# A change to a kernel

A Trainium2 kernel in raw Bass. Each change is traced through the code before it is run; then its result is given, and at the end why.

## The inputs

From the reference program:

~~~python
D_MODEL = 1024
BATCH = 1
SEQ = 256
DEPTH = 2
HEAD_DIM = 64
ATTN_SCALE = HEAD_DIM ** -0.5
ROPE_THETA = 10000.0
RMS_EPS = 1e-5
NEG_INF = -1e30
BAND_BLOCK = 128
SWA_Q_HEADS = 6
SWA_KV_HEADS = 2
SWA_GROUP = SWA_Q_HEADS // SWA_KV_HEADS
SWA_WINDOW = 128
MOBA_HEADS = 4
MOBA_BLOCK = 256
MOBA_TOPK = 3
MOBA_Q_CHUNK = 64
DIL_HEADS = 6
DIL_PATTERNS = ((128, 1), (512, 4), (2048, 16))
N_BRANCHES = 3
WIDTH_A = SWA_Q_HEADS * HEAD_DIM
KV_A = SWA_KV_HEADS * HEAD_DIM
WIDTH_B = MOBA_HEADS * HEAD_DIM
WIDTH_C = DIL_HEADS * HEAD_DIM
_IN_SIZES = (WIDTH_A, KV_A, KV_A, WIDTH_B, WIDTH_B, WIDTH_B,
             WIDTH_C, WIDTH_C, WIDTH_C, N_BRANCHES * D_MODEL)
IN_COLS = sum(_IN_SIZES)
SPLIT_POINTS = tuple(int(s) for s in np.cumsum(_IN_SIZES)[:-1])
D_FF_DENSE = 2816
N_EXPERTS = 8
TOP_K = 2
D_FF_EXPERT = 3584
N_DENSE = (DEPTH + 1) // 2
N_MOE = DEPTH // 2
kernel_name = 'hybrid_swa_moba_dilated_moe_trunk'
_drawn_inputs = setup_inputs
def setup_inputs(seed: int = 0) -> dict:
    key = jax.random.key(seed)
    ks = jax.random.split(key, 18)
    def dense(k, shape, fan_in):
        return jax.random.normal(k, shape, jnp.float32) * fan_in ** -0.5
    def gain(k, shape):
        return 1.0 + 0.02 * jax.random.normal(k, shape, jnp.float32)
    return {
        'x': jax.random.normal(ks[0], (BATCH, SEQ, D_MODEL), jnp.float32),
        'norm_mix': gain(ks[1], (DEPTH, D_MODEL)),
        'w_in': dense(ks[2], (DEPTH, D_MODEL, IN_COLS), D_MODEL),
        'attn_sinks': 0.5 * jax.random.normal(ks[3], (DEPTH, SWA_Q_HEADS), jnp.float32),
        'w_br_a': dense(ks[4], (DEPTH, WIDTH_A, D_MODEL), WIDTH_A),
        'w_br_b': dense(ks[5], (DEPTH, WIDTH_B, D_MODEL), WIDTH_B),
        'w_br_c': dense(ks[6], (DEPTH, WIDTH_C, D_MODEL), WIDTH_C),
        'w_out': dense(ks[7], (DEPTH, D_MODEL, D_MODEL), D_MODEL),
        'norm_ffn': gain(ks[8], (DEPTH, D_MODEL)),
        'w_ff_gate': dense(ks[9], (N_DENSE, D_MODEL, D_FF_DENSE), D_MODEL),
        'w_ff_up': dense(ks[10], (N_DENSE, D_MODEL, D_FF_DENSE), D_MODEL),
        'w_ff_down': dense(ks[11], (N_DENSE, D_FF_DENSE, D_MODEL), D_FF_DENSE),
        'w_router': dense(ks[12], (N_MOE, D_MODEL, N_EXPERTS), D_MODEL),
        'w_moe_gate': dense(ks[13], (N_MOE, N_EXPERTS, D_MODEL, D_FF_EXPERT), D_MODEL),
        'w_moe_up': dense(ks[14], (N_MOE, N_EXPERTS, D_MODEL, D_FF_EXPERT), D_MODEL),
        'w_moe_down': dense(ks[15], (N_MOE, N_EXPERTS, D_FF_EXPERT, D_MODEL), D_FF_EXPERT),
        'norm_final': gain(ks[16], (D_MODEL,)),
    }
def setup_inputs(seed=0):
    import zlib
    import numpy as np
    out = dict(_drawn_inputs(seed))
    spreads = {}
    factors = {'norm_mix': 3.13, 'attn_sinks': 4.887, 'norm_final': 8.177, 'norm_ffn': 3.176}
    for name, (base, spread) in spreads.items():
        noise = np.random.default_rng([zlib.crc32(name.encode()), seed]).standard_normal(out[name].shape)
        drawn = base * np.exp(spread * noise) if base else spread * noise
        out[name] = __import__('jax').numpy.asarray(drawn.astype(out[name].dtype))
    for name, factor in factors.items():
        out[name] = (out[name] * factor).astype(out[name].dtype)
    return out
~~~

## The kernel

This version passes the check below. Parts that the changes do not touch are left out, as marked.

~~~python
from contextlib import ExitStack
import numpy as np
import concourse.bass as bass
from concourse import mybir
P = 128
F32 = mybir.dt.float32
F32R = mybir.dt.float32r
I32 = mybir.dt.int32
ALU = mybir.AluOpType
ACT = mybir.ActivationFunctionType
AX = mybir.AxisListType.X
T, D = 256, 1024
TB, KT = T // P, D // P
DEPTH = 2
DH = 64
# ... lines 16 to 18 left out
FF_DENSE, FF_EXPERT, N_EXP = 2816, 3584, 8
COL = 512
FG = 256
UNIT = 4 * COL
RAW, SPLIT = 6, 3
HEADS = {"A": 6, "B": 4, "C": 6}
KV = {"A": 2, "B": 4, "C": 6}
QKV_COLS = sum(HEADS[b] + 2 * KV[b] for b in "ABC") * DH
QK_LEN = sum(HEADS[b] + KV[b] for b in "ABC") * DH
V_LEN = sum(KV[b] for b in "ABC") * DH
QK_AT, V_AT, O_AT, IN_AT = {}, {}, {}, {}
# ... lines 30 to 36 left out
IN_CG = (QKV_COLS + 3 * D) // COL
QKV_CG = QKV_COLS // COL
U_IN, U_BR, U_OUT = 0, 2 * IN_CG, 2 * IN_CG + 4
MIX_UNITS = U_OUT + 4
DENSE_G, EXPERT_G = FF_DENSE // FG, FF_EXPERT // FG
DENSE_UNITS, ITEM_UNITS = 3 * DENSE_G, 3 * EXPERT_G
MOE_U0 = 2 * MIX_UNITS + DENSE_UNITS
OVER = 3
ITEMS = N_EXP + OVER
TAIL = ITEM_UNITS - 4
QKT_BLOCKS = QK_LEN // (2 * DH)
# ... lines 48 to 53 stand in the diff
ATT_SLOT = 14
ROPE_SLOT = {3: "A", 6: "B", 10: "C"}
def head_place(b, h):
    if b == "A":
        return h % 3, h // 3, 3, h // 3, V_AT[b] + (h // 3) * DH
# ... lines 59 to 64 left out
        for a, n, what, to in ((IN_AT[b], nqk, "qk", QK_AT[b]), (IN_AT[b] + nqk, nv, "v", V_AT[b])):
# ... lines 66 to 71 left out
def bass_trunk(nc, x, norm_mix, w_in, attn_sinks, w_br, w_out, norm_ffn, w_ff_gate, w_ff_up, w_ff_down,
               w_router, w_moe_gate, w_moe_up, w_moe_down, norm_final, c_ident, c_masks, c_rope, c_route, out):
    ctx = ExitStack()
    with ctx:
        def sb(name, shape, dt=F32):
            return ctx.enter_context(nc.sbuf_tensor(name, shape, dt))
        def sem(name):
            return ctx.enter_context(nc.semaphore(name))
        bank = [ctx.enter_context(nc.psum_tensor(f"bank{i}", [P, COL], F32)) for i in range(8)]
# ... lines 81 to 83 left out
        xs = sb("xs", [P, TB, D])
        t_hi = sb("t_hi", [P, KT, T], F32R)
        t_lo = sb("t_lo", [P, KT, T], F32R)
        gates = sb("gates", [P, TB, 3 * D])
# ... lines 88 to 92 left out
        o_tok = h_tok
# ... lines 94 to 105 left out
        xg_hi = sb("xg_hi", [P, KT, P], F32R)
        xg_lo = sb("xg_lo", [P, KT, P], F32R)
# ... lines 108 to 121 left out
        r_log, r_eq, r_l2, r_first, r_second, r_sel, r_w, r_rank, r_slot, r_t = (table(TB, N_EXP) for _ in range(10))
        r_m1, r_m2, r_c, r_e, r_den, r_w1, r_w2 = (table(TB) for _ in range(7))
        r_over, r_cum, r_hot = (table(N_EXP) for _ in range(3))
        r_meta = table(4)
        item_slot, item_w = table(TB, ITEMS), table(TB, ITEMS)
        meta = sb("meta", [1, 4], I32)
        ident = sb("ident", [P, P])
        mask = sb("mask", [P, 3, T])
# ... lines 130 to 144 stand in the diff
        s_gain = sem("s_gain")
        s_route = sem("s_route")
        s_raw = [sem(f"s_raw{i}") for i in range(RAW)]
        s_hi = sem("s_hi")
        s_lo = sem("s_lo")
        s_used = sem("s_used")
# ... lines 151 to 157 left out
        s_trh = sem("s_trh")
        s_trl = sem("s_trl")
        s_evac = sem("s_evac")
# ... lines 161 to 165 left out
        s_sm = sem("s_sm")
# ... lines 167 to 171 left out
        s_o = sem("s_o")
        s_gate = sem("s_gate")
        s_mg = sem("s_mg")
        s_xs = sem("s_xs")
# ... lines 176 to 180 left out
        s_rw = sem("s_rw")
# ... lines 182 to 193 left out
        s_gal = sem("s_gal")
# ... lines 195 to 198 left out
        s_yl = sem("s_yl")
        s_cmb = sem("s_cmb")
        s_dh = sem("s_dh")
# ... lines 202 to 209 stand in the diff
        def unit0(l):
            return l * (MIX_UNITS + DENSE_UNITS)
        def moe_unit(i, j):
            return i * ITEM_UNITS + (MOE_U0 + j)
        def moe_turn(i, j):
            return i * (ITEM_UNITS // RAW) + raw_turn(MOE_U0 + j)
        def ff0(i):
            return i * EXPERT_G + DENSE_G
        def xs_before(n):
            return 4 * n
        def xs_before_item(i):
            return i * 4 + 12
        @block.sync
# ... lines 223 to 231 stand in the diff
                    if k == 0 and turn_value is not None:
                        sp.wait_ge(s_lo, turn_value)
                    sp.dma_start(to, src).then_inc(s_raw[slot], 16)
            def square(w, kh, cg):
                def parts(dst):
                    v = dst.rearrange("p (k c) -> p k c", k=4)
                    rows = w.rearrange("(k p) c -> p k c", p=P)
                    return [(v[:, q:q + 2, :], rows[:, 4 * kh + q:4 * kh + q + 2, cg * COL:(cg + 1) * COL]) for q in (0, 2)]
                return parts
            def gate_up(wg, wu, kh, g):
                def parts(dst):
# ... lines 243 to 246 left out
            def down(wd, g):
                def parts(dst):
# ... lines 249 to 251 left out
            def static(u, parts):
                fill(u, u - RAW + 1 if u >= RAW else None, parts)
            def mixer_stream(l):
                u = unit0(l)
                for cg in range(IN_CG):
                    if l == 0 and cg == 2:
                        for to, src in ((rope[:], c_rope), (mask[:], c_masks),
# ... lines 259 to 261 left out
                            sp.dma_start(to, src).then_inc(s_const, 16)
# ... lines 263 to 306 left out
            sp.wait_ge(s_meta, 1)
# ... lines 308 to 312 left out
            for t in range(TB):
                sp.wait_ge(s_y, t + 1)
                sp.dma_start(out[0, t * P:(t + 1) * P, :], h_tok[:, t, :]).then_inc(s_out, 16)
            sp.wait_ge(s_out, 16 * TB)
        @block.gpsimd
        def _(pool):
            def row(a, n):
                return a.rearrange("(o c) -> o c", o=1).broadcast_to([P, n])
            for n, g in ((1, norm_ffn[0]), (2, norm_mix[1]), (3, norm_ffn[1]), (4, norm_final)):
                pool.wait_ge(s_xg, 4 * n)
                if n % 2:
                    pool.wait_ge(s_o, NSTEP * (n + 1) // 2)
# ... lines 325 to 328 left out
        def _(pe):
            def product(to, l_hi, l_lo, r_hi, r_lo, first, last):
                pe.matmul(to, l_hi, r_hi, start=first, stop=False)
                pe.matmul(to, l_hi, r_lo, start=False, stop=False)
                return pe.matmul(to, l_lo, r_hi, start=False, stop=last)
# ... lines 334 to 336 left out
            def square(u, kh, banks, after_half=None):
                pe.wait_ge(s_lo, u + 1)
                for t, to in enumerate(banks):
                    for k in range(4):
                        kt = 4 * kh + k
                        last = product(to[:], t_hi[:, kt, t * P:(t + 1) * P], t_lo[:, kt, t * P:(t + 1) * P],
                                       *tile(u, k), kt == 0, kt == KT - 1)
                    if t == TB - 1:
                        last.then_inc(s_used, 1)
                    if after_half:
                        after_half(t)
            def transpose_act(call, half, src):
                for b in (2 * half, 2 * half + 1):
                    for k in range(2):
                        for t in range(TB):
                            last = pe.transpose(tr_bank(call, b)[:, (2 * k + t) * P:(2 * k + t + 1) * P],
                                                src[:, t, (2 * b + k) * P:(2 * b + k + 1) * P], ident[:])
                    last.then_inc(s_tr, 1)
            def transpose_stream(n):
                for half in range(2):
                    pe.wait_ge(s_xg, 4 * n + 2 * half + 2)
                    transpose_act(norm_call(n), half, h_tok)
                pe.wait_ge(s_trl, 4 * norm_call(n) + 2)
# ... lines 360 to 377 left out
            def scores(l, k):
# ... lines 379 to 382 left out
                if k >= 2:
                    pe.wait_ge(s_sm, NSTEP * l + k - 1)
                places = [(j, *head_place(br, h)[:4]) for j, h in enumerate(heads)]
                for n_issued, (j, qb, qh, kb, kh) in enumerate(sorted(places, key=lambda p: p[2])):
# ... lines 387 to 389 left out
                    half = qh
# ... lines 391 to 393 left out
            def prob_transpose(l, k):
                _, t, heads = STEPS[k]
                pe.wait_ge(s_p, NSTEP * l + k + 1)
                if k:
                    pe.wait_ge(s_ptc, NSTEP * l + k)
# ... lines 399 to 401 left out
            def weigh_values(l, k):
                br, t, heads = STEPS[k]
                pe.wait_ge(s_ptc, NSTEP * l + k + 1)
                if k:
                    pe.wait_ge(s_o, NSTEP * l + k)
# ... lines 407 to 413 left out
            def attention_round(l, r):
                if r < NSTEP:
                    scores(l, r)
                if 0 <= r - LAG_PV < NSTEP:
                    weigh_values(l, r - LAG_PV)
                if 0 <= r - LAG_PT < NSTEP:
                    prob_transpose(l, r - LAG_PT)
            def mixer(l):
# ... lines 422 to 425 left out
                for j in range(2 * IN_CG):
                    cg = j // 2
                    if j == 1:
# ... lines 429 to 442 stand in the diff
                    ch, kh = j // 2, j % 2
# ... lines 444 to 450 stand in the diff
                            pe.wait_ge(s_mg, 4 * l + 1 + t)
                        for kt in range(4 * kh, 4 * kh + 4):
                            br = next(b for b in range(3) if kt < bounds[b + 1])
# ... lines 454 to 468 stand in the diff
                    for k in range(4):
                        kt = 4 * kh + k
                        last = product(bank[2 * par + t if tbs > 1 else par][:], l_hi[:, kt, t * P:(t + 1) * P],
                                       l_lo[:, kt, t * P:(t + 1) * P], *tile(u, k), kt == 0, kt == KT - 1)
                last.then_inc(s_used, 1)
# ... lines 474 to 480 left out
            def down(u, par, tbs, acc, ready_a, ready, first, last_group, halves=False):
                pe.wait_ge(s_atl, ready_a)
                pe.wait_ge(s_lo, ready)
                for ch in range(2):
                    for t in range(tbs):
                        for f in range(2):
                            a = (tbs * f + t) * P
                            last = product(acc(t, ch)[:], aT_hi[:, par, a:a + P], aT_lo[:, par, a:a + P],
                                           *tile(u, 2 * f + ch), first and f == 0, last_group and f == 1)
                    if halves and ch == 0:
                        last.then_inc(s_dh, 1)
                last.then_inc(s_used, 1)
# ... lines 493 to 499 stand in the diff
                if k:
                    down(u + 2, 1 - par, tbs, acc, done, uval + 3, first, False)
            mixer(0)
            transpose_stream(1)
            def acc2(t, ch):
# ... lines 505 to 511 stand in the diff
                    group(n + 3 * q, pair * RAW + (n + 3 * q), (3 + q) % 2, TB, acc2, t_hi, t_lo, pair * 2 + (3 + q), 1, False)
            n += 3 * (DENSE_G - 3)
            act_transpose((DENSE_G - 1) % 2, TB, DENSE_G)
# ... lines 515 to 527 stand in the diff
            E = N_EXP
            pe.matmul(bank[7][:, 0:E], c_before, r_sel[:, 0, :], start=True, stop=True)
            pe.matmul(bank[7][:, E:2 * E], c_ones, r_sel[:, 0, :], start=True, stop=False)
            pe.matmul(bank[7][:, E:2 * E], c_before, r_sel[:, 1, :], start=False, stop=True)
            pe.matmul(bank[7][:, 2 * E:3 * E], c_ones, r_sel[:, 0, :], start=True, stop=False)
            pe.matmul(bank[7][:, 2 * E:3 * E], c_ones, r_sel[:, 1, :], start=False, stop=True).then_inc(s_rank, 1)
            pe.wait_ge(s_htl, TB)
            def acc1(t, ch):
                return bank[2 + ch]
            def gather(i):
                pe.wait_ge(s_pick, i + 1)
                for b in range(2):
                    for j in range(4):
                        d = 4 * b + j
                        to = bank[4 + b][:, j * P:(j + 1) * P]
                        for t in range(TB):
                            pe.matmul(to, htok_hi[:, t, d * P:(d + 1) * P], pick[:, t, :], start=t == 0, stop=False)
# ... lines 545 to 552 stand in the diff
                first_group(i, 0)
            def middle(i):
                group(MOE_U0 + 2, moe_unit(i, 2), 1, 1, acc1, xg_hi, xg_lo, ff0(i) + 1, 1, True)
                pe.wait_ge(s_xs, xs_before_item(i))
# ... lines 557 to 595 left out
        def _(act):
            def split(u, turns, used):
                act.wait_ge(s_raw[u % RAW], turns)
                if used is not None:
                    act.wait_ge(s_used, used)
                act.copy(w_hi[:, u % SPLIT, :], raw_ring[:, u % RAW, :]).then_inc(s_hi, 1)
# ... lines 602 to 612 stand in the diff
                                       accum_out=ssq[:, ch, t:t + 1]).then_inc(s_ssq, 1)
                act.wait_ge(s_var, n + 1)
                act.activation(std[:], var[:], ACT.Sqrt).then_inc(s_std, 1)
            def round_transposed(call, half):
                for b in (2 * half, 2 * half + 1):
                    act.wait_ge(s_tr, 4 * call + b + 1)
                    act.copy(t_hi[:, 2 * b:2 * b + 2, :].rearrange("p k t -> p (k t)"), tr_bank(call, b)[:]).then_inc(s_trh, 1)
            def project_copy(l, cg, used):
                act.wait_ge(s_used, used)
                if cg == 0:
                    act.wait_ge(s_rstd, 2 * l + 1)
                for t in range(TB):
                    src, scale = bank[(2 * cg + t) % 4], rstd[:, t:t + 1]
# ... lines 626 to 640 left out
                    last.then_inc(s_evac, 1)
            def qk_copy(l, b):
                act.wait_ge(s_qkt, QKT_BANKS * l + b + 1)
                act.copy(qkT[:, 2 * b:2 * b + 2, :].rearrange("p k t -> p (k t)"), bank[4 + b % 4][:]).then_inc(s_qkc, 1)
            def exponentials(l, k):
                br, t, heads = STEPS[k]
                n = (t + 1) * P
                act.wait_ge(s_nm, NSTEP * l + k + 1)
# ... lines 649 to 655 left out
            def prob_copy(l, k):
                _, t, heads = STEPS[k]
                n = len(heads) * (t + 1) * P
                act.wait_ge(s_pt, NSTEP * l + k + 1)
                if k:
                    act.wait_ge(s_pv, NSTEP * l + k)
# ... lines 662 to 669 stand in the diff
                        for r in (2 * (j - ATT_SLOT), 2 * (j - ATT_SLOT) + 1):
                            if r < NSTEP:
# ... lines 672 to 695 stand in the diff
                    scale = rstd[:, t:t + 1] if tbs > 1 else 1.0
                    last = act.activation(sil[:, par, t, :], bank[2 * par + t if tbs > 1 else par][:, 0:FG], ACT.Silu,
                                          scale=scale)
                last.then_inc(s_sil, 1)
            def round_act(par, tbs, ready):
                n = 2 * tbs * P
                act.wait_ge(s_at, ready)
                act.copy(aT_hi[:, par, 0:n], bank[2 * par if tbs > 1 else par][:, 0:n]).then_inc(s_ath, 1)
            def turn(split_at, k, par, tbs, uval, done, last=False):
                if k:
                    round_act(1 - par, tbs, done)
                split_at(3)
                silu(par, tbs, uval + 2)
                if not last:
# ... lines 710 to 722 stand in the diff
            for g in range(3):
                turn(lambda j: static(n + j), g, g % 2, TB, n, g)
                n += 3 if g else 2
            with act.Fori(0, (DENSE_G - 3) // 2) as pair:
                for q in range(2):
                    v = n + 3 * q
                    turn(lambda j: split(v + j, pair * 32 + 32 * raw_turn(v + j), pair * RAW + (v + j - SPLIT + 1)),
                         1, (3 + q) % 2, TB, pair * RAW + v, pair * 2 + (3 + q))
# ... lines 731 to 739 stand in the diff
            for t in range(TB):
# ... lines 741 to 746 stand in the diff
                    turns, used = pair * 32 + turns, pair * RAW + used
                split(MOE_U0 + j, turns, used)
            def round_gathered(i):
                for b in range(2):
                    act.wait_ge(s_ga, i * 2 + (b + 1))
                    act.copy(xg_hi[:, 4 * b:4 * b + 4, :].rearrange("p k t -> p (k t)"), bank[4 + b][:]).then_inc(s_gah, 1)
# ... lines 753 to 758 left out
            def middle(i):
                turn(lambda j: split_at(i, 2 + j), 1, 1, 1, moe_unit(i, 2), ff0(i) + 1)
                act.wait_ge(s_bk, i + 1)
                act.copy(back_hi[:], bank[4][:, 0:T]).then_inc(s_bkh, 1)
# ... lines 763 to 768 left out
            def round_output(i):
                act.wait_ge(s_used, moe_unit(i, ITEM_UNITS))
                for ch in range(2):
                    act.copy(y_hi[:, ch * COL:(ch + 1) * COL], bank[2 + ch][:]).then_inc(s_yh, 1)
# ... lines 773 to 793 left out
            act.wait_ge(s_xs, xs_before_item(items))
            for t in range(TB):
                act.activation(squares[:, t * D:(t + 1) * D], xs[:, t, :], ACT.Square, accum_out=ssq[:, 0, t:t + 1]).then_inc(s_ssq, 1)
# ... lines 797 to 799 left out
        def _(dve):
            steps = [0]
            def link(ins):
                steps[0] += 1
                ins.then_inc(s_dve, 1)
                dve.wait_ge(s_dve, steps[0])
# ... lines 806 to 809 left out
            def split(u, rounded):
                dve.wait_ge(s_hi, rounded)
                s = u % SPLIT
                dve.tensor_tensor(w_lo[:, s, :], raw_ring[:, u % RAW, :], w_hi[:, s, :].bitcast(F32),
                                  ALU.subtract).then_inc(s_lo, 1)
            def static(u):
                split(u, u + 1)
            def norm(n):
                dve.wait_ge(s_ssq, 4 * n + 4)
                link(dve.tensor_tensor(ssum[:], ssq[:, 0, :], ssq[:, 1, :], ALU.add))
                dve.tensor_scalar(var[:], ssum[:], 1.0 / D, EPS, ALU.mult, ALU.add).then_inc(s_var, 1)
                dve.wait_ge(s_std, n + 1)
                dve.reciprocal(rstd[:], std[:]).then_inc(s_rstd, 1)
# ... lines 823 to 830 stand in the diff
            def split_transposed(call, half):
                for b in (2 * half, 2 * half + 1):
                    dve.wait_ge(s_trh, 4 * call + b + 1)
                    to = slice(2 * b, 2 * b + 2)
# ... lines 835 to 840 stand in the diff
                heads = HEADS[br] + KV[br]
                n = 8 if heads == 8 else heads // 2
                half = DH // 2
                for t in range(TB):
                    for a in range(QK_AT[br], QK_AT[br] + heads * DH, n * DH):
# ... lines 846 to 853 left out
            def mask_and_max(l, k):
                br, t, heads = STEPS[k]
                nh, n, b = len(heads), (t + 1) * P, k % 4
                dve.wait_ge(s_sc, NSTEP * l + k + 1)
                if k >= 3:
                    dve.wait_ge(s_pt, NSTEP * l + k - 2)
# ... lines 860 to 863 left out
                last.then_inc(s_sm, 1)
                dve.wait_ge(s_sm, NSTEP * l + k + 1)
# ... lines 866 to 869 left out
                dve.tensor_scalar(nmx[:, b, 0:nh], mx[:, b, 0:nh], -1.0, None, ALU.mult).then_inc(s_nm, 1)
            def reciprocals(l, k):
                br, t, heads = STEPS[k]
                nh, b = len(heads), k % 4
                dve.wait_ge(s_p, NSTEP * l + k + 1)
                if k >= 4:
                    dve.wait_ge(s_o, NSTEP * l + k - 3)
# ... lines 877 to 879 left out
            def outputs(l, k):
                br, t, heads = STEPS[k]
                nh, b = len(heads), k % 4
                dve.wait_ge(s_pv, NSTEP * l + k + 1)
                a = O_AT[br] + heads[0] * DH
                dve.tensor_tensor(o_tok[:, t, a:a + nh * DH].rearrange("p (h c) -> p h c", h=nh),
                                  bank[7][:, 0:nh * DH].rearrange("p (h c) -> p h c", h=nh),
                                  each(rden[:, b, 0:nh], DH), ALU.mult).then_inc(s_o, 1)
            def merge(l, ch, t):
                dve.wait_ge(s_gate, 4 * l + 2 * ch + t + 1)
                g = [gates[:, t, b * D + ch * COL:b * D + (ch + 1) * COL] for b in range(3)]
                for b in range(3):
                    last = dve.tensor_tensor(g[b], g[b], bank[(6 * ch + 3 * t + b) % 8][:], ALU.mult)
                link(last)
                link(dve.tensor_tensor(g[0], g[0], g[1], ALU.add))
                dve.tensor_tensor(g[0], g[0], g[2], ALU.add).then_inc(s_mg, 1)
            def add_to_stream(t, ch, src):
                a = xs[:, t, ch * COL:(ch + 1) * COL]
# ... lines 898 to 905 stand in the diff
                        apply_rope(l, ROPE_SLOT[j])
                    if j >= ATT_SLOT:
                        for r in (2 * (j - ATT_SLOT), 2 * (j - ATT_SLOT) + 1):
                            if r < NSTEP:
                                mask_and_max(l, r)
                            if 0 <= r - LAG_PT < NSTEP:
# ... lines 912 to 940 stand in the diff
                    to, s, up = act_tok[:, par, t, :], sil[:, par, t, :], bank[2 * par + t if tbs > 1 else par][:, FG:2 * FG]
                    if tbs > 1:
                        last = dve.scalar_tensor_tensor(out=to, in0=up, scalar=rstd[:, t:t + 1], in1=s, op0=ALU.mult, op1=ALU.mult)
                    else:
                        last = dve.tensor_tensor(to, s, up, ALU.mult)
                last.then_inc(s_act, 1)
            def split_act(par, tbs, ready):
                n = 2 * tbs * P
                dve.wait_ge(s_ath, ready)
                dve.tensor_tensor(aT_lo[:, par, 0:n], bank[2 * par if tbs > 1 else par][:, 0:n],
                                  aT_hi[:, par, 0:n].bitcast(F32), ALU.subtract).then_inc(s_atl, 1)
            def turn(split_at, k, par, tbs, done, last=False):
                if k:
                    split_act(1 - par, tbs, done)
                split_at(3)
                times_up(par, tbs, done + 1)
                if not last:
# ... lines 958 to 975 stand in the diff
                n += 3 if g else 2
            with dve.Fori(0, (DENSE_G - 3) // 2) as pair:
                for q in range(2):
# ... lines 979 to 982 left out
            for ch in range(2):
                dve.wait_ge(*((s_used, n + 1) if ch else (s_dh, 1)))
# ... lines 985 to 1001 stand in the diff
                link(dve.tensor_tensor(r_t, r_eq, over(c_desc, TB), ALU.mult))
                link(dve.tensor_reduce(r_den, r_t, AX, ALU.max))
                link(dve.tensor_tensor(chosen, r_t, each(r_den, E), ALU.is_equal))
                if src is r_log:
                    link(dve.scalar_tensor_tensor(out=r_l2, in0=r_first, scalar=-3e38, in1=r_log, op0=ALU.mult, op1=ALU.add))
            dve.tensor_tensor(r_sel, r_first, r_second, ALU.add).then_inc(s_sel, 1)
            dve.tensor_tensor(r_c, r_m2, r_m1, ALU.subtract).then_inc(s_rexpin, 1)
            for t in range(TB):
                dve.wait_ge(s_hth, t + 1)
                dve.scalar_tensor_tensor(out=htok_lo[:, t, :], in0=h_tok[:, t, :], scalar=rstd[:, t:t + 1],
                                         in1=htok_hi[:, t, :].bitcast(F32), op0=ALU.mult, op1=ALU.subtract).then_inc(s_htl, 1)
# ... lines 1013 to 1018 stand in the diff
                link(dve.tensor_scalar(r_den, r_e, 1.0, None, ALU.add))
                link(dve.reciprocal(r_w1, r_den))
                link(dve.tensor_tensor(r_w2, r_e, r_w1, ALU.mult))
                dve.tensor_tensor(r_first, r_first, each(r_w1, E), ALU.mult)
                link(dve.tensor_tensor(r_second, r_second, each(r_w2, E), ALU.mult))
# ... lines 1024 to 1031 stand in the diff
                    link(dve.scalar_tensor_tensor(out=r_hot, in0=r_cum, scalar=float(j + 1), in1=r_over,
                                                  op0=ALU.is_equal, op1=ALU.mult))
                    for src, to in ((r_slot, item_slot), (r_w, item_w)):
                        link(dve.tensor_tensor(r_t, src, over(r_hot, TB), ALU.mult))
                        link(dve.tensor_reduce(to[:, :, E + j], r_t, AX, ALU.add))
                    link(dve.tensor_tensor(r_hot, r_hot, c_expert, ALU.mult))
                    link(dve.tensor_reduce(r_meta[:, 1 + j:2 + j], r_hot, AX, ALU.add))
                dve.tensor_copy(meta[:], r_meta[0:1, :]).then_inc(s_meta, 1)
# ... lines 1040 to 1051 left out
            def split_gathered(i):
                for b in range(2):
                    dve.wait_ge(s_gah, i * 2 + (b + 1))
                    to = slice(4 * b, 4 * b + 4)
                    dve.tensor_tensor(xg_lo[:, to, :].rearrange("p k t -> p (k t)"), bank[4 + b][:],
                                      xg_hi[:, to, :].bitcast(F32).rearrange("p k t -> p (k t)"),
                                      ALU.subtract).then_inc(s_gal, 1)
            def head(i):
                pick_tokens(i)
                if isinstance(i, int):
# ... lines 1062 to 1068 stand in the diff
                        split_at(i, j)
                    split_gathered(i)
                turn(lambda j: split_at(i, j), 0, 0, 1, ff0(i))
            def middle(i):
                turn(lambda j: split_at(i, 2 + j), 1, 1, 1, ff0(i) + 1)
                dve.wait_ge(s_bkh, i + 1)
                dve.tensor_tensor(back_lo[:], bank[4][:, 0:T], back_hi[:].bitcast(F32), ALU.subtract).then_inc(s_bkl, 1)
# ... lines 1076 to 1081 left out
            def split_output(i):
                for ch in range(2):
                    dve.wait_ge(s_yh, i * 2 + (ch + 1))
                    a = slice(ch * COL, (ch + 1) * COL)
                    dve.tensor_tensor(y_lo[:, a], bank[2 + ch][:], y_hi[:, a].bitcast(F32), ALU.subtract).then_inc(s_yl, 1)
# ... lines 1087 to 1092 left out
            with dve.Fori(0, N_EXP - 1) as i:
# ... lines 1094 to 1098 left out
                split_gathered(i + 1)
                split_act(1, 1, ff0(i + 1))
                split_output(i)
# ... lines 1102 to 1107 stand in the diff
            add_output(N_EXP - 1)
            dve.wait_ge(s_meta, 1)
            items = dve.value_load(meta[0:1, 0:1], min_val=N_EXP, max_val=ITEMS)
# ... lines 1111 to 1118 left out
            dve.tensor_scalar(var[:], ssq[:, 0, :], 1.0 / D, EPS, ALU.mult, ALU.add).then_inc(s_var, 1)
            dve.wait_ge(s_std, 5)
            dve.reciprocal(rstd[:], std[:]).then_inc(s_rstd, 1)
            dve.wait_ge(s_rstd, 5)
            dve.wait_ge(s_gain, 16 * 4)
            for t in range(TB):
                dve.scalar_tensor_tensor(out=h_tok[:, t, :], in0=xs[:, t, :], scalar=rstd[:, t:t + 1], in1=gain[:],
                                         op0=ALU.mult, op1=ALU.mult).then_inc(s_y, 1)
# ... lines 1127 to 1142 left out
    before = (k[:, None] < k[None, :])
# ... lines 1144 to 1146 left out
    return (np.eye(P, dtype=f), np.ascontiguousarray(masks.astype(f)), np.ascontiguousarray(tables.astype(f)),
            np.ascontiguousarray(route.astype(f)))
# ... lines 1149 to 1170 left out
~~~

## The check

Each version is built for the chip and then run in the instruction-level simulator with its race detector on. The run must end, and the outputs must be finite and agree with the reference within bounds. A version can fail by a data race, a semaphore race, a deadlock, NaN or inf, wrong values, a read of memory that it has not written, or a refusal by the build. The simulator fills memory that was never written with NaN and refuses most reads of bytes that still belong to an earlier tile.

## Change 1, to the kernel above

~~~diff
--- before.py
+++ after.py
@@ -48,6 +48,7 @@
 QKT_BANKS = QKT_BLOCKS // 2
 STEPS = [(b, 0, list(range(i, min(i + 4, HEADS[b])))) for b in "ABC" for i in range(0, HEADS[b], 4)]
 STEPS += [(b, 1, [i, i + 1]) for b in "ABC" for i in range(0, HEADS[b], 2)]
+FIRST_HALF_STEPS = 1 + max(k for k, (b, _, hs) in enumerate(STEPS) if O_AT[b] + hs[0] * DH < COL)
 LAG_PT, LAG_PV = 2, 3
 NSTEP = len(STEPS)
 QKT_SLOT = {9: (0, 2), 11: (2, 4), 13: (4, 7)}
@@ -130,15 +131,15 @@
         rope = sb("rope", [P, TB, 2, DH])
         sinks = sb("sinks", [P, DEPTH, HEADS["A"]])
         router = sb("router", [P, KT, N_EXP])
-        router_hi = sb("router_hi", [P, KT, N_EXP], F32R)
-        router_lo = sb("router_lo", [P, KT, N_EXP], F32R)
+        router_parts = sb("router_parts", [P, KT, 2 * N_EXP], F32R)
+        router_hi, router_lo = router_parts[:, :, 0:N_EXP], router_parts[:, :, N_EXP:2 * N_EXP]
         route = val[:, :, :].rearrange("p t c -> p (t c)")[:, 0:3 * P + 2 * N_EXP]
         c_before, c_ones, c_slot = route[:, 0:P], route[:, P:2 * P], route[:, 2 * P:3 * P]
         c_desc, c_expert = route[:, 3 * P:3 * P + N_EXP], route[:, 3 * P + N_EXP:3 * P + 2 * N_EXP]
         ssq = sb("ssq", [P, 2, TB])
         ssum, var, std, rstd = (sb(n, [P, TB]) for n in ("ssum", "var", "std", "rstd"))
         mx, nmx, den, sink_d, sink_e, rden = (sb(n, [P, 4, 4]) for n in ("mx", "nmx", "den", "sink_d", "sink_e", "rden"))
-        s_x = sem("s_x")
+        s_x = [sem(f"s_x{ch}") for ch in range(2)]
         s_ident = sem("s_ident")
         s_const = sem("s_const")
         s_gain0 = sem("s_gain0")
@@ -202,8 +203,8 @@
         s_dve = sem("s_dve")
         s_out = sem("s_out")
         def tr_bank(call, b):
-            return bank[(4, 5, 6, 7)[b] if call % 4 == 1 else (4, 5, 2, 3)[b]]
-        out_bank = [[bank[6], bank[7]], [bank[0], bank[1]]]
+            return bank[((4, 5, 2, 3), (4, 5, 6, 7), (4, 5, 2, 3), (0, 1, 2, 3))[call % 4][b]]
+        out_bank = [[bank[4], bank[5]], [bank[6], bank[7]]]
         def norm_call(n):
             return 4 * (n // 2) + 3 * (n % 2)
         block = ctx.enter_context(nc.Block())
@@ -223,9 +224,13 @@
         def _(sp):
             def row(a, n):
                 return a.rearrange("(o c) -> o c", o=1).broadcast_to([P, n])
-            sp.dma_start(xs[:], x[0].rearrange("(t p) c -> p t c", p=P)).then_inc(s_x, 16)
+            def load_x(ch):
+                a = slice(ch * COL, (ch + 1) * COL)
+                sp.dma_start(xs[:, :, a], x[0].rearrange("(t p) c -> p t c", p=P)[:, :, a]).then_inc(s_x[ch], 16)
+            load_x(0)
             sp.dma_start(gain, row(norm_mix[0], D)).then_inc(s_gain0, 16)
             sp.dma_start(ident[:], c_ident).then_inc(s_ident, 16)
+            load_x(1)
             def fill(u, turn_value, parts):
                 slot = u % RAW
                 for k, (to, src) in enumerate(parts(raw_ring[:, slot, :])):
@@ -429,14 +434,18 @@
                         pe.wait_ge(s_trl, 16 * l + 4)
                     if j % 2 == 0 and cg >= 2:
                         pe.wait_ge(s_evac, 2 * IN_CG * l + 2 * (cg - 2) + 2)
-                    after = (lambda t: attention_round(l, 2 * (j - ATT_SLOT) + t)) if j >= ATT_SLOT else None
+                    def after(t):
+                        if j >= ATT_SLOT:
+                            attention_round(l, 2 * (j - ATT_SLOT) + t)
+                        if j == 2 * IN_CG - 1 and t == 0:
+                            pe.wait_ge(s_o, NSTEP * l + FIRST_HALF_STEPS)
+                            pe.wait_ge(s_sm, NSTEP * (l + 1))
+                            transpose_act(4 * l + 1, 0, o_tok)
                     square(u + j, j % 2, [bank[(2 * cg + t) % 4] for t in range(TB)], after)
                     if j in QKT_SLOT:
                         for b in range(*QKT_SLOT[j]):
                             qk_bank(l, b)
                 pe.wait_ge(s_o, NSTEP * (l + 1))
-                pe.wait_ge(s_evac, 2 * IN_CG * (l + 1))
-                transpose_act(4 * l + 1, 0, o_tok)
                 transpose_act(4 * l + 1, 1, o_tok)
                 bounds = (0, 3, 5, 8)
                 for j in range(4):
@@ -444,7 +453,9 @@
                     if j < 2:
                         pe.wait_ge(s_trl, 16 * l + 4 + 2 * kh + 2)
                     pe.wait_ge(s_lo, u + U_BR + j + 1)
-                    for t in range(TB):
+                    for t in ((1, 0) if j == 0 else (0, 1)):
+                        if j == 0:
+                            pe.wait_ge(s_evac, 2 * IN_CG * (l + 1) - (2 if t else 0))
                         if ch and t == 1 and kh == 0:
                             pe.wait_ge(s_mg, 4 * l + 1)
                         if ch and kh == 1:
@@ -454,15 +465,21 @@
                             last = product(bank[(6 * ch + 3 * t + br) % 8][:], t_hi[:, kt, t * P:(t + 1) * P],
                                            t_lo[:, kt, t * P:(t + 1) * P], *tile(u + U_BR + j, kt % 4),
                                            kt == bounds[br], kt == bounds[br + 1] - 1)
+                        if j == 3 and t == 0:
+                            pe.wait_ge(s_mg, 4 * l + 2)
+                            transpose_act(4 * l + 2, 0, gates)
                     last.then_inc(s_used, 1)
-                for kh in range(2):
-                    pe.wait_ge(s_mg, 4 * l + 2 * kh + 2)
-                    transpose_act(4 * l + 2, kh, gates)
-                    pe.wait_ge(s_trl, 16 * l + 8 + 2 * kh + 2)
-                    for ch in range(2):
-                        if kh == 0:
-                            pe.wait_ge(s_mg, 4 * l + 3 + ch)
-                        square(u + U_OUT + 2 * kh + ch, kh, out_bank[ch])
+                pe.wait_ge(s_trl, 16 * l + 8 + 2)
+                square(u + U_OUT, 0, out_bank[0])
+                pe.wait_ge(s_mg, 4 * l + 3)
+                def second_half(t):
+                    if t == 0:
+                        pe.wait_ge(s_mg, 4 * l + 4)
+                        transpose_act(4 * l + 2, 1, gates)
+                square(u + U_OUT + 1, 0, out_bank[1], second_half)
+                pe.wait_ge(s_trl, 16 * l + 8 + 4)
+                for ch in range(2):
+                    square(u + U_OUT + 2 + ch, 1, out_bank[ch])
             def gate_up(u, kh, par, tbs, l_hi, l_lo, ready):
                 pe.wait_ge(s_lo, ready)
                 for t in range(tbs):
@@ -493,7 +510,7 @@
             def group(u, uval, par, tbs, acc, l_hi, l_lo, done, k, first, parts=None):
                 gate_up(u, 0, par, tbs, l_hi, l_lo, uval + 1)
                 if parts is not None:
-                    pe.wait_ge(s_trl, parts)
+                    pe.wait_ge(*parts)
                 if k:
                     act_transpose(1 - par, tbs, done)
                 gate_up(u + 1, 1, par, tbs, l_hi, l_lo, uval + 2)
@@ -505,7 +522,7 @@
                 return bank[4 + 2 * ch + t]
             n = MIX_UNITS
             for g in range(3):
-                group(n, n, g % 2, TB, acc2, t_hi, t_lo, g, g, g == 1, 4 * 3 + 4 if g == 0 else None)
+                group(n, n, g % 2, TB, acc2, t_hi, t_lo, g, g, g == 1, (s_trl, 4 * 3 + 4) if g == 0 else None)
                 n += 3 if g else 2
             with pe.Fori(0, (DENSE_G - 3) // 2) as pair:
                 for q in range(2):
@@ -515,13 +532,14 @@
             down(n, (DENSE_G - 1) % 2, TB, acc2, DENSE_G, n + 1, False, True, halves=True)
             mixer(1)
             transpose_stream(3)
-            pe.wait_ge(s_trl, 4 * 7 + 4)
             pe.wait_ge(s_rw, 2)
-            for t in range(TB):
-                for kt in range(KT):
-                    last = product(bank[0][:, t * N_EXP:(t + 1) * N_EXP], t_hi[:, kt, t * P:(t + 1) * P],
-                                   t_lo[:, kt, t * P:(t + 1) * P], router_hi[:, kt, :], router_lo[:, kt, :],
-                                   kt == 0, kt == KT - 1)
+            for kt in range(KT):
+                if kt == KT // 2:
+                    pe.wait_ge(s_trl, 4 * 7 + 4)
+                for t in range(TB):
+                    to = bank[0][:, 2 * t * N_EXP:2 * (t + 1) * N_EXP]
+                    pe.matmul(to, t_hi[:, kt, t * P:(t + 1) * P], router_parts[:, kt, :], start=kt == 0, stop=False)
+                    last = pe.matmul(to, t_lo[:, kt, t * P:(t + 1) * P], router_parts[:, kt, :], start=False, stop=kt == KT - 1)
             last.then_inc(s_log, 1)
             pe.wait_ge(s_sel, 1)
             pe.wait_ge(s_route, 16)
@@ -545,8 +563,8 @@
                             last = pe.matmul(to, htok_lo[:, t, d * P:(d + 1) * P], pick[:, t, :], start=False, stop=t == 1)
                     last.then_inc(s_ga, 1)
             def first_group(i, j):
-                pe.wait_ge(s_gal, i * 2 + 2)
-                group(MOE_U0 + j, moe_unit(i, 0), 0, 1, acc1, xg_hi, xg_lo, ff0(i), 0, False)
+                pe.wait_ge(s_gal, i * 2 + 1)
+                group(MOE_U0 + j, moe_unit(i, 0), 0, 1, acc1, xg_hi, xg_lo, ff0(i), 0, False, (s_gal, i * 2 + 2))
             def head(i):
                 pe.wait_ge(s_xs, xs_before_item(i))
                 gather(i)
@@ -602,11 +620,8 @@
             def static(u):
                 split(u, 32 * raw_turn(u), u - SPLIT + 1 if u >= SPLIT else None)
             def norm(n):
-                if n == 0:
-                    act.wait_ge(s_x, 16)
                 for ch in range(2):
-                    if n:
-                        act.wait_ge(s_xs, xs_before(n) - 2 + 2 * ch)
+                    act.wait_ge(*((s_xs, xs_before(n) - 2 + 2 * ch) if n else (s_x[ch], 16)))
                     for t in range(TB):
                         a = (2 * ch + t) * COL
                         act.activation(squares[:, a:a + COL], xs[:, t, ch * COL:(ch + 1) * COL], ACT.Square,
@@ -662,8 +677,6 @@
                 act.copy(probT[:, 0:n], bank[6][:, 0:n]).then_inc(s_ptc, 1)
             def mixer(l):
                 u = unit0(l)
-                for half in range(2):
-                    round_transposed(4 * l, half)
                 norm(2 * l)
                 for j in range(2 * IN_CG):
                     if j >= ATT_SLOT:
@@ -672,24 +685,28 @@
                                 exponentials(l, r)
                             if 0 <= r - LAG_PT < NSTEP:
                                 prob_copy(l, r - LAG_PT)
+                    if j == 2 * IN_CG - 1:
+                        round_transposed(4 * l + 1, 0)
                     if j % 2 == 1:
                         project_copy(l, j // 2, u + j + 1)
                     if j in QKT_SLOT:
                         for b in range(*QKT_SLOT[j]):
                             qk_copy(l, b)
+                    if j == 2 * IN_CG - 1:
+                        round_transposed(4 * l + 1, 1)
                     static(u + j + SPLIT)
-                for half in range(2):
-                    round_transposed(4 * l + 1, half)
                 for ch in range(2):
                     for t in range(TB):
                         g = gates[:, t, :].rearrange("p (b c) -> p b c", b=3)[:, :, ch * COL:(ch + 1) * COL]
                         act.activation(g, g, ACT.Sigmoid).then_inc(s_gate, 1)
-                for j in range(U_BR, U_OUT):
+                for j in range(U_BR, MIX_UNITS):
+                    if j == U_BR + 3:
+                        round_transposed(4 * l + 2, 0)
+                    if j == U_OUT + 1:
+                        round_transposed(4 * l + 2, 1)
                     static(u + j + SPLIT)
                 for half in range(2):
-                    round_transposed(4 * l + 2, half)
-                    for j in (2 * half, 2 * half + 1):
-                        static(u + U_OUT + j + SPLIT)
+                    round_transposed(4 * l + 3, half)
             def silu(par, tbs, used):
                 act.wait_ge(s_used, used)
                 for t in range(tbs):
@@ -710,13 +727,14 @@
                     split_at(4)
                     if k:
                         split_at(5)
-            for u in range(SPLIT):
-                static(u)
+            round_transposed(0, 0)
+            static(0)
+            round_transposed(0, 1)
+            static(1)
+            static(2)
             mixer(0)
             act.wait_ge(s_const, 64)
-            act.copy(router_hi[:], router[:]).then_inc(s_rw, 1)
-            for half in range(2):
-                round_transposed(3, half)
+            act.copy(router_hi, router[:]).then_inc(s_rw, 1)
             norm(1)
             act.wait_ge(s_rstd, 2)
             n = MIX_UNITS
@@ -731,9 +749,9 @@
             n += 3 * (DENSE_G - 3)
             round_act((DENSE_G - 1) % 2, TB, DENSE_G)
             static(n + SPLIT)
+            for half in range(2):
+                round_transposed(4, half)
             mixer(1)
-            for half in range(2):
-                round_transposed(7, half)
             norm(3)
             act.wait_ge(s_log, 1)
             act.wait_ge(s_rstd, 4)
@@ -741,6 +759,7 @@
                 act.activation(htok_hi[:, t, :], h_tok[:, t, :], ACT.Copy, scale=rstd[:, t:t + 1]).then_inc(s_hth, 1)
             act.wait_ge(s_rexpin, 1)
             act.activation(r_e, r_c, ACT.Exp).then_inc(s_rexp, 1)
+            act.activation(nmx[:, 0, 0:1], mx[:, 0, 0:1], ACT.Silu)
             def split_at(i, j, pair=None):
                 turns, used = moe_turn(i, j) * 32, moe_unit(i, j - SPLIT + 1)
                 if pair is not None:
@@ -823,8 +842,7 @@
             def times_gain(n, ch):
                 if ch == 0:
                     dve.wait_ge(*((s_gain, 16 * n) if n else (s_gain0, 16)))
-                if n:
-                    dve.wait_ge(s_xs, 4 * n - 2 + 2 * ch)
+                dve.wait_ge(*((s_xs, 4 * n - 2 + 2 * ch) if n else (s_x[ch], 16)))
                 a = slice(ch * COL, (ch + 1) * COL)
                 for t in range(TB):
                     dve.tensor_tensor(h_tok[:, t, a], xs[:, t, a], gain[:, a], ALU.mult).then_inc(s_xg, 1)
@@ -835,6 +853,12 @@
                     dve.tensor_tensor(t_lo[:, to, :].rearrange("p k t -> p (k t)"), tr_bank(call, b)[:],
                                       t_hi[:, to, :].bitcast(F32).rearrange("p k t -> p (k t)"),
                                       ALU.subtract).then_inc(s_trl, 1)
+            def split_before_transposed(u, call, half):
+                if half:
+                    split_transposed(call, 0)
+                static(u)
+                if half:
+                    split_transposed(call, 1)
             def apply_rope(l, br):
                 end = IN_AT[br] + (HEADS[br] + KV[br]) * DH
                 dve.wait_ge(s_evac, 2 * IN_CG * l + 2 * -(-end // COL))
@@ -898,8 +922,6 @@
                 dve.tensor_tensor(a, a, src[:], ALU.add).then_inc(s_xs, 1)
             def mixer(l):
                 u = unit0(l)
-                for half in range(2):
-                    split_transposed(4 * l, half)
                 norm(2 * l)
                 for j in range(2 * IN_CG):
                     if j in ROPE_SLOT:
@@ -912,29 +934,30 @@
                                 reciprocals(l, r - LAG_PT)
                             if 0 <= r - LAG_PV < NSTEP:
                                 outputs(l, r - LAG_PV)
+                    if j == 2 * IN_CG - 1:
+                        for half in range(2):
+                            split_transposed(4 * l + 1, half)
                     static(u + j + SPLIT)
-                for half in range(2):
-                    split_transposed(4 * l + 1, half)
-                for j in range(U_BR, U_OUT):
-                    static(u + j + SPLIT)
-                    if j == U_BR + 1:
-                        dve.wait_ge(s_used, u + j + 1)
-                        for t in range(TB):
-                            merge(l, 0, t)
-                dve.wait_ge(s_trh, 16 * l + 10)
+                static(u + U_BR + SPLIT)
+                dve.wait_ge(s_used, u + U_BR + 2)
+                for t in range(TB):
+                    merge(l, 0, t)
+                static(u + U_BR + 1 + SPLIT)
+                static(u + U_BR + 2 + SPLIT)
                 split_transposed(4 * l + 2, 0)
                 dve.wait_ge(s_used, u + U_OUT)
                 for t in range(TB):
                     merge(l, 1, t)
+                static(u + U_BR + 3 + SPLIT)
+                split_transposed(4 * l + 2, 1)
                 static(u + U_OUT + SPLIT)
                 static(u + U_OUT + 1 + SPLIT)
-                split_transposed(4 * l + 2, 1)
                 for ch in range(2):
-                    static(u + U_OUT + 2 + ch + SPLIT)
                     dve.wait_ge(s_used, u + U_OUT + 2 + ch + 1)
                     for t in range(TB):
                         add_to_stream(t, ch, out_bank[ch][t])
                     times_gain(2 * l + 1, ch)
+                    split_before_transposed(u + U_OUT + 2 + ch + SPLIT, 4 * l + 3, ch)
             def times_up(par, tbs, done):
                 dve.wait_ge(s_sil, done)
                 for t in range(tbs):
@@ -958,18 +981,16 @@
                     split_at(4)
                     if k:
                         split_at(5)
-            dve.wait_ge(s_x, 16)
             for ch in range(2):
                 times_gain(0, ch)
-            for u in range(SPLIT):
+            split_before_transposed(0, 0, 1)
+            for u in range(1, SPLIT):
                 static(u)
             mixer(0)
-            for half in range(2):
-                split_transposed(3, half)
             norm(1)
             dve.wait_ge(s_rstd, 2)
             dve.wait_ge(s_rw, 1)
-            dve.tensor_tensor(router_lo[:], router[:], router_hi[:].bitcast(F32), ALU.subtract).then_inc(s_rw, 1)
+            dve.tensor_tensor(router_lo, router[:], router_hi.bitcast(F32), ALU.subtract).then_inc(s_rw, 1)
             n = MIX_UNITS
             for g in range(3):
                 turn(lambda j: static(n + j), g, g % 2, TB, g)
@@ -985,17 +1006,22 @@
                 for t in range(TB):
                     add_to_stream(t, ch, bank[4 + 2 * ch + t])
                 times_gain(2, ch)
-            static(n + SPLIT)
+            split_before_transposed(n + SPLIT, 4, 1)
             mixer(1)
-            for half in range(2):
-                split_transposed(7, half)
             norm(3)
             dve.wait_ge(s_rstd, 4)
             E = N_EXP
             dve.wait_ge(s_log, 1)
             dve.wait_ge(s_route, 16)
-            for t in range(TB):
-                link(dve.tensor_scalar(r_log[:, t, :], bank[0][:, t * E:(t + 1) * E], rstd[:, t:t + 1], None, ALU.mult))
+            for part, to in ((1, r_t), (0, r_log)):
+                for t in range(TB):
+                    src, scale = bank[0][:, (2 * t + part) * E:(2 * t + part + 1) * E], rstd[:, t:t + 1]
+                    if part:
+                        last = dve.tensor_scalar(to[:, t, :], src, scale, None, ALU.mult)
+                    else:
+                        last = dve.scalar_tensor_tensor(out=to[:, t, :], in0=src, scalar=scale, in1=r_t[:, t, :],
+                                                        op0=ALU.mult, op1=ALU.add)
+                link(last)
             for src, top, chosen in ((r_log, r_m1, r_first), (r_l2, r_m2, r_second)):
                 link(dve.tensor_reduce(top, src, AX, ALU.max))
                 link(dve.tensor_tensor(r_eq, src, each(top, E), ALU.is_equal))
@@ -1013,6 +1039,7 @@
             dve.wait_ge(s_rank, 1)
             rank = bank[7][:, 0:TB * E].rearrange("p (t e) -> p t e", t=TB)
             link(dve.scalar_tensor_tensor(out=r_rank, in0=rank, scalar=1.0, in1=r_sel, op0=ALU.add, op1=ALU.mult))
+            dve.tensor_scalar(r_over, bank[7][:, 2 * E:3 * E], float(P), None, ALU.is_gt)
             link(dve.tensor_scalar(item_slot[:, :, 0:E], r_rank, -1.0, None, ALU.add))
             def weigh_choices():
                 dve.wait_ge(s_rexp, 1)
@@ -1024,8 +1051,7 @@
                 link(dve.tensor_tensor(r_w, r_first, r_second, ALU.add))
                 link(dve.tensor_copy(item_w[:, :, 0:E], r_w))
             def overflow_items():
-                dve.tensor_scalar(r_slot, r_rank, -1.0 - P, None, ALU.add)
-                link(dve.tensor_scalar(r_over, bank[7][:, 2 * E:3 * E], float(P), None, ALU.is_gt))
+                link(dve.tensor_scalar(r_slot, r_rank, -1.0 - P, None, ALU.add))
                 link(dve.tensor_tensor_scan(r_cum, c_ones[:, 0:E], r_over, 0.0, ALU.mult, ALU.add))
                 dve.tensor_scalar(r_meta[:, 0:1], r_cum[:, E - 1:E], float(E), None, ALU.add)
                 for j in range(OVER):
@@ -1062,7 +1088,6 @@
                     weigh_choices()
                     weigh_picked(i)
                     split_gathered(i)
-                    overflow_items()
                 else:
                     weigh_picked(i)
                     for j in range(SPLIT):
@@ -1102,6 +1127,7 @@
                 split_at(i, ITEM_UNITS + 2)
                 turn(lambda j: split_at(i, ITEM_UNITS + j), 0, 0, 1, ff0(i + 1))
                 add_output(i)
+            overflow_items()
             middle(N_EXP - 1)
             split_act(1, 1, ff0(N_EXP))
             split_output(N_EXP - 1)
~~~

### Trace

1. The hunks, in diff order.
 - `FIRST_HALF_STEPS` is a new constant.
 - `router_parts` [P, 8, 16] replaces two tiles; `router_hi` and `router_lo` become its column halves. `s_x` becomes two semaphores.
 - `tr_bank`: call%4 = 3 now uses banks 0-3. `out_bank` becomes banks 4,5 and 6,7.
 - SP: `x` is loaded in two column halves.
 - PE mixer: the first half of call 4l+1's transposes moves into slot j=21. Branch unit 0 runs t=1 first. Both halves of call 4l+2's transposes move inside neighbouring units.
 - `group` takes a (semaphore, value) pair. The router's matmuls become kt-outer, t-inner, 16 columns wide, in bank 0. `first_group` starts on half of `s_gal`.
 - ACT and DVE: transposed copies and weight splits are reordered to match. `norm` and `times_gain` wait on `s_x[ch]`. A dummy Silu is added on `nmx`/`mx`.
 - DVE: the router logits are summed from two parts. `r_over` moves earlier, and `overflow_items` moves after the expert loop.

2. Sizes. QKV_COLS = (10+12+18)*64 = 2560, so IN_CG = 5632/512 = 11 and the last slot is j=21. STEPS holds 5 steps for t=0 and 3+2+3 = 8 for t=1, so NSTEP = 13. Slots 14..21 give rounds 0..15, and round 15 does `weigh_values` of step 12.

3. Start of the run. Does any reader use `xs` before its half has landed? `times_gain` and the Square of column half ch both wait for `s_x[ch]` at 16, and each load increments its own semaphore. ACT order is round(0,0), split 0, round(0,1); DVE order is split_transposed(0,0), `static(0)`, split_transposed(0,1). DVE waits only for work that ACT reaches without needing a later DVE result. Closed.

4. Transposes at j=21. Are banks 4,5 still being read as score banks, and is `o_tok` complete? `pe.wait_ge(s_sm, NSTEP * (l + 1))` asks for all 13 steps to be through `mask_and_max`'s `s_sm`, and the last scores were issued in round 12. The O_AT lines are left out; if A, B and C lie in order at 0, 384 and 640, the last step that starts below column 512 is B t=1 heads 0,1, k=8, so `s_o` must reach 9. `outputs(8)` belongs to round 11, before this point. ACT then overwrites `t_hi` kt 0-3, while the remaining t=1 matmuls of j=21 read kt 4-7. No clash.

5. Does slot 21 deadlock? DVE runs `outputs(12)` before its transposed splits; that needs `s_pv` 13 from PE round 15, which comes after t=1 and needs `s_lo` u+22, given by slot 18's split. PE's second half waits for `s_o` 13, raised by `outputs(12)`, which reads bank 7, with bank 6 already drained because step 12's `s_ptc` precedes its values. PE's branch unit 0 needs `s_lo` u+23, given by slot 19. The chain moves forward.

6. Branch unit 0 uses bank 3t+br. For t=1 it touches 3 and 4; column group 9 filled banks 2,3 and 10 filled 0,1. The wait for `s_evac` at 22(l+1)-2 covers group 9, and the full count covers t=0's banks 0,1. Bank 4 is covered by `s_trl` at 16l+6. The exact `s_evac` increments are partly in left-out lines; the printed counts are two per group.

7. Branch unit 3. After t=0, `s_mg` 4l+2 says that both ch=0 merges are done, so gates columns 0-511 are final and banks 3,4,5 were read. Transposes go to 4,5. ACT rewrites `t_hi` kt 0-3 while t=1 reads kt 4-7. DVE gives `static(U_BR+3)` before the merges, so PE can enter unit 3; ACT's split U_BR+5 needs only unit 2 used. No cycle.

8. Output units. `out_bank[0]` = 4,5 follows `s_trl` 16l+10. `out_bank[1]` = 6,7 follows `s_mg` 4l+3, the merge that reads 6,7,0. Transposes to 2,3 follow `s_mg` 4l+4. ACT's units U_BR+7 to U_BR+10 wait for used counts U_BR+5 to U_BR+8; DVE has supplied `static` U_BR+6 and U_BR+7 before its first `s_used` wait for output, which is what PE needs for its last two units. Then banks 0,1 receive call 4l+3, free since the merges. The accumulators in 4-7 begin only after both `s_xg` halves, hence after every `add_to_stream` read. Ordered.

9. Router operands. ACT writes `router_hi`, then DVE writes `router_lo`, each incrementing `s_rw`; PE waits for 2. Bank 0 last held transposes of call 7 block 0, whose `s_trl` is covered by 4*7+2. Memory and sources are fine.

10. Router accumulation. The new order is `for kt ...: for t ...:` with `to = bank[0][:, 2*t*N_EXP:2*(t+1)*N_EXP]` and `start=kt == 0`. So t=0 owns columns 0-15 and t=1 columns 16-31 of one 2 KiB bank, all 128 partitions, with both groups open together. Is the start of the second group harmless to the first? The Trainium skill's PSUM page says the first-matmul flag clears the written bits of the whole bank over the quadrants written, not just of the columns written, and that a following matmul without it overwrites where the bit is clear.

11. By hand:
 - kt=0, t=0: the hi matmul starts, writes columns 0-15 and sets their bits; the lo matmul adds.
 - kt=0, t=1: start clears every bit of bank 0, then sets those of columns 16-31; lo adds.
 - kt=1, t=0: the hi matmul has start False, but the bits of columns 0-15 are clear. It overwrites, and kt=0's sum is gone; lo then adds.
 - kt=4 and kt=7: both groups accumulate normally.
 The first 128 tokens therefore get logits from kt 1..7 only, and the second 128 get all eight. The old loop had t outside, so each group was finished before the next start; finished data survive because only bits are cleared.

12. Does anything restore the lost term? DVE reads `bank[0][:, (2 * t + part) * E:...]`, scales by `rstd` and sums the two parts. No line adds kt=0 again. The lost part is 128 of 1024 contraction terms, about a third of a logit's typical size in root-mean-square terms. Top-2 choices and weights of many of tokens 0-127 change, and with them whole expert outputs. All values stay finite, since overwriting yields written, finite data.

13. Remaining places. `first_group` reads `xg` kt 0-3 after `s_gal` 2i+1, and kt 4-7 after 2i+2 through `parts`. The dummy Silu reads `mx` column 0 of slot 0, written in step 12, and follows `s_rexpin`, raised by DVE later than all `mx`/`nmx` writes. `r_over` now reads bank 7 right after `s_rank`, so the moved `overflow_items` no longer needs the bank. `s_meta` is raised after item 6, needing nothing that waits for it in printed lines; the SP stream before its `s_meta` wait is left out.

14. Weighing. The reordered transposes and bank moves close on printed waits, and no certain stall or unordered access turned up. The interleaved router groups in bank 0 lose kt=0 for t=0 on every schedule, because PE issue order alone fixes it. The forecast is a run that ends with finite outputs and wrong values.

Verdict before the run: it gives wrong values (chance of passing: 5 in 100).

### Result

The version failed with a data race.

~~~text
RaceCondition: Single-core race (core 0)
READ(gates) without proper synchronization with prior op WRITE(gates) which is Activation instruction #123, but this READ is only synchronized with Activation instructions through #120.
Prior Instruction I-4498 : ACT Activation wait:S[s_used]>=22 out=[dt.float32@gates_set+2560:[[6144, 128], [1, 512]]] in=[dt.float32@bank0_set:[[512, 128], [1, 512]], 0, dt.float32@rstd_set:[[2, 128], [1, 1]], 0] func=ActivationFunctionType.Copy  update:S[s_evac]++1
Current Instruction I-4510 : ACT Activation out=[dt.float32@gates_set+512:[[6144, 128], [1024, 3], [1, 512]]] in=[dt.float32@gates_set+512:[[6144, 128], [1024, 3], [1, 512]], 0, 1, 0] func=ActivationFunctionType.Sigmoid  update:S[s_gate]++1
~~~

## Trying a fix

The message pairs two ACT instructions: I-4498, #123, a Copy that waits for `s_used` 22 and writes `gates` at 2560 = 2*1024+512, the last column group; and I-4510, the Sigmoid that reads that group. ACT is known complete only through #120. Formerly PE took `s_evac` 2 * IN_CG * (l + 1) before every transpose of call 4l+1, so ACT's `s_tr` wait proved the copies complete. The change moved that wait to branch unit 0; the second-half transposes now follow `s_o` alone. Issue order on ACT is not completion, so ACT must wait for the full `s_evac` itself, which leaves the early transposes alone. Separately, steps 10 and 11 found the router's shared-bank start; giving each t its own bank keeps the kt-outer order.

~~~diff
--- before.py
+++ after.py
@@ -538,5 +538,5 @@
                     pe.wait_ge(s_trl, 4 * 7 + 4)
                 for t in range(TB):
-                    to = bank[0][:, 2 * t * N_EXP:2 * (t + 1) * N_EXP]
+                    to = bank[t][:, 0:2 * N_EXP]
                     pe.matmul(to, t_hi[:, kt, t * P:(t + 1) * P], router_parts[:, kt, :], start=kt == 0, stop=False)
                     last = pe.matmul(to, t_lo[:, kt, t * P:(t + 1) * P], router_parts[:, kt, :], start=False, stop=kt == KT - 1)
@@ -696,4 +696,5 @@
                         round_transposed(4 * l + 1, 1)
                     static(u + j + SPLIT)
+                act.wait_ge(s_evac, 2 * IN_CG * (l + 1))
                 for ch in range(2):
                     for t in range(TB):
@@ -1016,5 +1017,5 @@
             for part, to in ((1, r_t), (0, r_log)):
                 for t in range(TB):
-                    src, scale = bank[0][:, (2 * t + part) * E:(2 * t + part + 1) * E], rstd[:, t:t + 1]
+                    src, scale = bank[t][:, part * E:(part + 1) * E], rstd[:, t:t + 1]
                     if part:
                         last = dve.tensor_scalar(to[:, t, :], src, scale, None, ALU.mult)
~~~

The new wait counts 22 increments per layer, all from copies that ACT issued earlier, so it orders every gate write before the Sigmoids and cannot wait on a later ACT line. Banks 0 and 1 held blocks 0 and 1 of call 7, both covered by `s_trl` 30 before the router starts; `s_sel` covers DVE's reads before reuse. The remaining risk is another ordering lost in the reshuffle, perhaps in left-out lines. Chance of passing: 80 in 100.

The patched version passed the check.

The pass confirms that the added wait orders the Sigmoids after the copies; the router edit was never run alone, and nothing was run on a chip. "ACT must wait" is too strong: the same wait on PE before `transpose_act(4 * l + 1, 1, o_tok)` would also carry the order. Set before both passes, the patch also holds the ch=0 Sigmoids for column group 10, which they do not read.

## Why change 1 failed

The deciding rule, as the message shows it: program order on ACT does not order one activation's read after another's write. Before the change, PE's full `s_evac` count reached ACT through `s_tr`.

The Trainium skill's VectorE page reports stale same-engine reads, a ScalarE accumulator case among them, but finds one intervening DVE op enough there. Several ACT instructions stand between this pair, so harm on a chip is unclear.

The trace in hindsight. Step 5 walked slot 21 for deadlock only, and step 6 treated the moved `s_evac` wait as a guard of banks 2, 3 and 0, 1. Neither asked what else the removed wait had ordered. The Sigmoid's read of `gates` right after slot 21 was never visited, so step 14's claim that no unordered access turned up is false. The printed lines pointed to it, though the lines of `project_copy` that write `gates` are left out: `act.activation(g, g, ACT.Sigmoid)` has no wait of its own, and the diff removes the PE wait that stood before the transposes ACT waits for.

Steps 10 to 12 hold for the chip, by the skill's zero-region rule. The first run stopped at the race, in layer 0's mixer, before reaching the router, so that fault was never seen in a run. Step 14's forecast of a run that ends with wrong values is false, since the race comes earlier and stops the run. The patched version has neither: `to = bank[t][:, 0:2 * N_EXP]` gives each group its own bank, and DVE reads from `bank[t]`.

To carry over. When a wait on one engine is removed or moved later, list every engine that received its ordering through later semaphores, including the engine that raised the waited semaphore, and check every access on them that relied on that order, an engine's reads of its own earlier writes among them.
